# A change to a kernel

A Trainium2 kernel in raw Bass. Each change is traced through the code before it is run; then its result is given, and at the end why.

## The inputs

From the reference program:

~~~python
D_MODEL = 1024
BATCH = 1
SEQ = 256
DEPTH = 2
HEAD_DIM = 64
EPS = 1e-6
SWA_Q_HEADS = 8
SWA_KV_HEADS = 2
SWA_GROUP = SWA_Q_HEADS // SWA_KV_HEADS
WINDOW = 128
BLOCK = 128
SWA_WIDTH = SWA_Q_HEADS * HEAD_DIM
KV_WIDTH = SWA_KV_HEADS * HEAD_DIM
SSM_WIDTH = D_MODEL // 2
SSM_GROUP_CH = 16
SSM_GROUPS = SSM_WIDTH // SSM_GROUP_CH
SSM_STATE = 64
DT_MIN = 0.001
DT_MAX = 0.1
EVEN_IN = SWA_WIDTH + 2 * KV_WIDTH + SSM_WIDTH
EVEN_MIX = SWA_WIDTH + SSM_WIDTH
SB_HEADS = D_MODEL // HEAD_DIM
SB_WIDTH = SB_HEADS * HEAD_DIM
SB_BLOCK = 128
D_FF = -(-8 * D_MODEL // (3 * 256)) * 256
N_EVEN = (DEPTH + 1) // 2
N_ODD = DEPTH // 2
DEPTH_2 = 1
M_HEADS = 4
M_HEAD_DIM = 128
M_WIDTH = M_HEADS * M_HEAD_DIM
CONV_W = 4
CHUNK = 128
A_HEADS = 8
A_HEAD_DIM = 64
A_WIDTH = A_HEADS * A_HEAD_DIM
DIL_PATTERNS = ((128, 1), (512, 4), (2048, 16))
N_BUCKETS = 32
MAX_DISTANCE = 2048
MIX_WIDTH = M_WIDTH + A_WIDTH
IN_COLS = 3 * M_WIDTH + 2 * M_HEADS + 3 * A_WIDTH
PEER_HEADS = 8
def setup_inputs(seed=0):
    out = dict(first_inputs(seed))
    for name, value in second_inputs(seed + 1).items():
        if name != "x":
            out[name + "_2"] = value
    return out
def setup_inputs(seed=0):
    import zlib
    import numpy as np
    out = dict(_drawn_inputs(seed))
    spreads = {}
    factors = {'even_norm': 7.186,
     'q_norm': 8.0,
     'k_norm': 8.0,
     'sinks': 4.777,
     'ssm_a_re': 8.0,
     'ssm_b_re': 3.072,
     'ssm_b_im': 3.118,
     'ssm_c_re': 3.052,
     'ssm_c_im': 3.043,
     'ssm_b_glu': 8.0,
     'odd_norm': 4.078,
     'norm1_g_2': 4.67,
     'conv_b_2': 6.433,
     'ig_b_2': 200.0,
     'mh_norm_g_2': 8.0,
     'skip_m_2': 8.0,
     'qn_g_2': 8.0,
     'kn_g_2': 8.0,
     'norm2_g_2': 8.0,
     'w_query_2': 5.814,
     'sub_keys1_2': 5.986,
     'sub_keys2_2': 5.9,
     'expert_u_2': 6.449,
     'expert_v_2': 5.792}
    for name, (base, spread) in spreads.items():
        noise = np.random.default_rng([zlib.crc32(name.encode()), seed]).standard_normal(out[name].shape)
        drawn = base * np.exp(spread * noise) if base else spread * noise
        out[name] = __import__('jax').numpy.asarray(drawn.astype(out[name].dtype))
    for name, factor in factors.items():
        out[name] = (out[name] * factor).astype(out[name].dtype)
    return out
~~~

## The kernel

This version passes the check below. Parts that the changes do not touch are left out, as marked.

~~~python
from contextlib import ExitStack
import numpy as np
import concourse.bass as bass
from concourse import mybir
P = 128
D = 1024
T = 256
NT = T // P
KC = D // P
RING = 3
UNROLL = 2 * RING
FC = 2816 // P
HD = 64
SG = 16
LC = 4
NB = T // LC
# ... lines 17 to 22 left out
HALF = NE1 // 2
OWN_LOWS = HALF + 2
SHARED_LOWS = (27, 51)
# ... lines 26 to 42 left out
LASTS = [("even", "out", 7), ("mlp0", "down", FC - 1), ("odd", "out", 7), ("mlp1", "down", FC - 1),
         ("mix", "out", 7), ("peer", "v", NE1 - 1)]
STAGE_OF = {"mlp0": 1, "mlp1": 3}
# ... lines 46 to 54 left out
def strip_names():
    names = []
    def mlp(n):
        names.extend([(n, "gate", 0), (n, "up", 0)])
        for c in range(1, FC):
            names.extend([(n, "gate", c), (n, "up", c), (n, "down", c - 1)])
# ... lines 61 to 63 left out
    names += [("even", "out", j) for j in range(4)] + [("even", "glu", j) for j in range(2)]
    names += [("even", "out", j) for j in range(4, 8)]
    mlp("mlp0")
# ... lines 67 to 77 left out
AT = {name: n for n, name in enumerate(STRIPS)}
# ... lines 79 to 82 left out
    at = 0
# ... lines 84 to 93 left out
N_PARAM = _columns(PARAM, [
    ("even_norm", KC), ("mlp0_norm", KC), ("odd_norm", KC), ("mlp1_norm", KC), ("mix_norm", KC),
    ("peer_norm", KC), ("q_norm", 1), ("k_norm", 1), ("sinks", NH), ("a_re", SG), ("a_im", SG),
    ("log_dt", SG), ("ssm_d", 4), ("b_glu", 4), ("conv_w", 16), ("conv_b", 4), ("ig_b", 1),
    ("fg_b", 1), ("mh_norm", MH), ("skip", MH), ("qn", 4), ("kn", 4)])
def build(nc, A, out):
    with ExitStack() as ctx:
        def sb(name, shape, dt=F32):
            return ctx.enter_context(nc.sbuf_tensor(name, shape, dt))
        def sem(name):
            return ctx.enter_context(nc.semaphore(name))
# ... lines 105 to 119 left out
        stat = sb("stat", [P, 8])
        key_at = sb("key_at", [P, 2, T, 2], F16)
        gate2 = sb("gate2", [P, T, 2, 2], F16)
        gate_rest = sb("gate_rest", [P, T])
        iota_b = sb("iota_b", [P, P], F16)
        iota_half = sb("iota_half", [P, 2, 2, HALF], F16)
        ARENA = NE1 * T
        arena = sb("arena", [P, ARENA])
        ps = ctx.enter_context(nc.psum_tensor("ps", [P, 8, 512], F32))
        def k(name, a=0, b=None):
            lo, hi = CONST[name]
            return const[:, lo + a:(hi if b is None else lo + b)]
        def prm(name, a=0, b=None):
            lo, hi = PARAM[name]
            return param[:, lo + a:(hi if b is None else lo + b)]
        class Lay:
            def __init__(self, at=0):
                self.at = at
            def __call__(self, *shape):
                n = int(np.prod(shape))
                assert self.at + n <= ARENA, (self.at, n)
                v = arena[:, self.at:self.at + n]
                self.at += n
                if len(shape) == 2:
                    v = v.rearrange("p (a b) -> p a b", a=shape[0])
                if len(shape) == 3:
                    v = v.rearrange("p (a b c) -> p a b c", a=shape[0], b=shape[1])
                return v
        ident = k("ident")
        ones = k("ones")
        L = Lay()
        e_u = L(4, LC, NB)
        e_qk = L(5, T)
        e_v = L(NT, P)
        e_B = L(2, 4, P)
        e_BC = L(2, 2, SG * 16).rearrange("p a b (c d) -> p a b c d", d=16)
        e_F = L(2, SG, LC * 32).rearrange("p a b (c d) -> p a b c d", d=32)
# ... lines 157 to 162 stand in the diff
        e_sq_at = L.at
        e_sq = L(5, T)
        e_rt = L(5, T)
# ... lines 166 to 171 stand in the diff
        e_h = L(2, 2, 4 * (NB + 1)).rearrange("p a b (c d) -> p a b c d", d=NB + 1)
        e_sm = L(6, 2 * NH)
        e_mark = L.at
        e_X = L(2, LC, SG * 32).rearrange("p a b (c d) -> p a b c d", d=32)
        e_after = L.at
        L.at = e_mark
        e_y = L(4, T)
# ... lines 179 to 184 stand in the diff
        e_Fc = L(2, SG, LC * 16).rearrange("p a b (c d) -> p a b c d", d=16)
        L.at = e_mark
        e_mixT = L(KC, T)
        L = Lay()
        f_silu = L(2, T)
        f_act = L(2, T)
        f_wide = L(2, 2, T)
        L = Lay(2048)
        o_v = L(NT, D)
        o_qT = L(8, T)
        o_kT = L(8, T)
        o_t = L(2, 3 * P)
        o_sp = L(4, 3 * P)
        o_before = L(3 * P)
        o_sp_hi, o_sp_lo = (a.rearrange("p (h b) -> p h b", h=2) for a in (halves_hi, halves_lo))
        o_w0 = L(4, 3 * P)
        o_w = L(4, 3 * P)
        o_mixT = L(KC, T)
        L = Lay(1024)
        m_up = L(4, T + 3)
        m_x_at = L.at
        m_cv = L(4, T)
        m_cs = L(4, T)
        m_x = Lay(m_x_at)(MH, 3 * P)
        m_cT = L(4, T)
        m_sz = L(4, T)
        m_vm = L(NT, 512)
        m_va = L(NT, 512)
        m_qk = L(8, T)
        m_pT_at = L.at
        m_sq = L(8, T)
        m_rt = L(8, T)
        m_PT = Lay(m_pT_at)(NH, 3 * P)
        m_S = L(NH, 3 * P)
        m_bias = L(NH, T)
        m_wqk = L(2, MH, P)
        m_qm = L(MH, T)
# ... lines 222 to 226 left out
        m_hm = Lay(m_d_at)(MH, T)
# ... lines 228 to 231 left out
        act = arena[:, 0:NE1 * T].rearrange("p (e t) -> p e t", t=T)
        L = Lay(FREE_TILES * T)
        keys_s = L(2, D)
        r_q = L(2, T)
        r_sc = L(2 * PH, NT, P)
        r_v = L(NT, 2 * PH, TOPK)
        r_i = L(NT, 2 * PH, TOPK)
        r_if = L(NT, 2 * PH, TOPK)
        r_c = L(2, 256)
        r_vc = L(NT, PH, TOPK)
        r_ic = L(NT, PH, TOPK)
        r_hl = L(2, NT * PH * TOPK)
        r_hlf = L(2, NT * PH * TOPK)
        r_e = L(3, NT * PH * TOPK)
        r_sum = L(1, NT * PH)
        spare = xn[:, :, :].rearrange("p a b -> p (a b)").bitcast(F16).rearrange("p (g b) -> p g b", g=4)
        up_rest = [scale_row, gate_rest[:, :]]
        oh_second = spare[:, :, 0:4 * P]
        oh_gate = spare[:, :, 4 * P:4 * P + 8 * HALF]
        strip_landed = [sem(f"strip_landed{i}") for i in range(RING)]
        part_done = sem("part_done")
        strip_done = sem("strip_done")
        high_ready = sem("high_ready")
        low_ready = sem("low_ready")
        small_in = [sem(f"small_in{i}") for i in range(8)]
        zeroed = sem("zeroed")
        decay4 = sem("decay4")
        decay_rows = sem("decay_rows")
        in_pow = sem("in_pow")
        in_wide = sem("in_wide")
        in_turned = sem("in_turned")
        in_ready = sem("in_ready")
        out_pow = sem("out_pow")
        out_ready = sem("out_ready")
        x_done = sem("x_done")
        x_out = sem("x_out")
        v_turned = sem("v_turned")
        v_out = sem("v_out")
# ... lines 270 to 275 stand in the diff
        scale_wide = sem("scale_wide")
        scale_ready = sem("scale_ready")
        gate_wide = sem("gate_wide")
        up_wide = sem("up_wide")
        gate_scaled = sem("gate_scaled")
        up_scaled = sem("up_scaled")
        hT_high = sem("hT_high")
        hT_low = sem("hT_low")
        mix_high = sem("mix_high")
        mix_low = sem("mix_low")
        a_ready = sem("a_ready")
        a_high = sem("a_high")
        evac = sem("evac")
        silu_ready = sem("silu_ready")
        ff_ready = sem("ff_ready")
        prm_act = sem("prm_act")
        prm_dve = sem("prm_dve")
        sq_ready = sem("sq_ready")
        sq_summed = sem("sq_summed")
        rs_ready = sem("rs_ready")
        rt_wide = sem("rt_wide")
        rt_used = sem("rt_used")
        rt_ready = sem("rt_ready")
        score_done = sem("score_done")
        score_out = sem("score_out")
        shifted = sem("shifted")
        exp_done = sem("exp_done")
        probs = sem("probs")
        prob_scale = sem("prob_scale")
        pT_done = sem("pT_done")
        pT_out = sem("pT_out")
        pv_done = sem("pv_done")
        pv_out = sem("pv_out")
        back = sem("back")
        y_done = sem("y_done")
        y_sum = sem("y_sum")
        y_gelu = sem("y_gelu")
# ... lines 313 to 363 left out
        dve_chain = sem("dve_chain")
        pool_chain = sem("pool_chain")
        out_done = sem("out_done")
        block = ctx.enter_context(nc.Block())
        class Chain:
            def __init__(self, eng, s):
                self.eng, self.s, self.n = eng, s, 0
            def add(self, ins):
                self.n += 1
                ins.then_inc(self.s, 1)
            def wait(self):
                self.eng.wait_ge(self.s, self.n)
            def link(self, ins):
                self.add(ins)
                self.wait()
# ... lines 379 to 395 left out
        def _(sp):
# ... lines 397 to 407 left out
            with sp.Fori(1, rounds) as i:
                for j in range(RING):
                    sp.wait_ge(low_ready, RING * i + (j + 1 - RING))
                    sp.dma_start(ring[:, j, :], A["strips"][RING * i + j]).then_inc(strip_landed[j], 16)
            for n in range(rounds * RING, NS):
                sp.wait_ge(low_ready, n + 1 - RING)
# ... lines 414 to 422 left out
        def _(pe):
# ... lines 424 to 426 left out
            def low_halves(w):
                n, i = w[2:]
                pe.wait_ge(low_ready, n + 1 if i is None else UNROLL * i + (n + 1))
# ... lines 430 to 516 left out
            def rows(w, hi, lo, first, last):
                if last:
                    low_halves(w)
                for a in range(NT):
                    for b in range(2):
# ... lines 522 to 525 left out
                        if last:
                            mm = pe.matmul(o, hi[:, tok], w[1][:, cols], start=False, stop=True)
                        if last and not (a and b):
                            mm.then_inc(part_done, 1)
                if not last:
# ... lines 531 to 542 left out
            def head_sums(sq, chunks, bank):
                for c in range(chunks):
                    mm = pe.matmul(ps[0:16, bank, 0:T], k("head_sel", 16 * c, 16 * c + 16), sq[:, c, :],
# ... lines 546 to 564 left out
            def even():
# ... lines 566 to 574 left out
                def block_in():
                    pe.wait_ge(in_ready, 2 * (LC - 1))
                    pe.wait_ge(evac, nproj[0])
                    for j in range(4):
                        for part in range(2):
                            for t in range(LC):
                                for q in range(4):
                                    lo, at = 32 * q, (2 * j + part) * NB
                                    m = (e_E[lo:lo + 32, part, LC - 2 - t, j, :] if t < LC - 1
                                         else e_B[lo:lo + 32, part, j, :])
                                    mm = pe.matmul(ps[:, 4 + q, at:at + NB], m, e_u[lo:lo + 32, j, t, :],
# ... lines 586 to 602 left out
                def y_at(j, t, n=1):
                    return ps[:, 4 + j % 2, t * NB:(t + n) * NB]
# ... lines 605 to 615 left out
                def y_state(j):
                    pe.wait_ge(back, j + 1)
                    for t in range(LC):
                        for part in range(2):
                            for q in range(4):
                                last = t == LC - 1
                                mm = pe.matmul(y_at(j, t)[32 * q:32 * q + 32], e_F[:, part, 4 * j + q, 0 if last else t + 1, :],
                                               e_h[:, j % 2, part, q, 1:NB + 1] if last
                                               else e_h[:, j % 2, part, q, 0:NB],
                                               start=last and part == 0, stop=(part == 1),
                                               skip_group_check=True)
                    mm.then_inc(y_done, 1)
                def glu(cs):
                    for n in range(2):
                        w = split(AT[("even", "glu", n)])
# ... lines 631 to 697 left out
                glu(range(4))
                out_rows(0, "even", range(4, 8), slots=EVEN_SLOTS)
            def mlp(n, name):
                base = AT[(name, "gate", 0)]
# ... lines 702 to 719 left out
                last = base + 2 + 3 * (FC - 2)
                gate_up(last, 4 + (FC - 1) % 2)
                down(last + 2, FC - 2)
                down(last + 3, FC - 1)
# ... lines 724 to 872 left out
            def peer():
# ... lines 874 to 893 left out
                def up(e, i=None):
# ... lines 895 to 915 left out
                for e in range(UNROLL):
                    up(e)
                with pe.Fori(1, HALF // UNROLL) as i:
                    for e in range(UNROLL):
                        up(e, i)
                rest = HALF // UNROLL * UNROLL
                for e in range(rest, HALF):
                    up(e)
# ... lines 924 to 938 left out
                with pe.Fori(0, HALF // UNROLL) as i:
                    for u in range(UNROLL):
                        up(HALF + u, i)
                        pair_behind(0, u, i)
                for e in range(rest, HALF):
                    up(HALF + e)
# ... lines 945 to 962 left out
            for n, (name, body) in enumerate([("even", even), ("mlp0", lambda: mlp(0, "mlp0")),
# ... lines 964 to 968 left out
        def _(sc):
# ... lines 970 to 989 left out
            def norm(i):
# ... lines 991 to 1020 left out
                if i == 0:
                    high_to(0)
                    small_wait(sc, "param")
                    sc.activation(e_p[:, 0, :], prm("log_dt"), ACT.Exp).then_inc(prm_act, 1)
                    sc.wait_ge(prm_dve, 1)
                    sc.activation(e_p[:, 3, :], e_p[:, 1, :], ACT.Exp).then_inc(prm_act, 1)
                    sc.wait_ge(prm_dve, 2)
                    sc.activation(e_p[:, 9, :], e_p[:, 6, :], ACT.Sin).then_inc(prm_act, 1)
                    sc.activation(e_p[:, 10, :], e_p[:, 7, :], ACT.Sin).then_inc(prm_act, 1)
# ... lines 1030 to 1041 left out
            def even():
# ... lines 1043 to 1101 left out
                sc.activation(e_m[:, :, 1:], e_p[:, 21, :].unsqueeze(2).broadcast_to([P, SG, NB - 1]),
# ... lines 1103 to 1149 left out
                def sigmoid(c):
                    if c % 2 == 0:
                        sc.wait_ge(strip_done, AT[("even", "glu", c // 2)] + 1)
# ... lines 1153 to 1167 left out
            def mlp(n, name):
                base = AT[(name, "gate", 0)]
# ... lines 1170 to 1412 left out
            for n, body in enumerate([even, lambda: mlp(0, "mlp0"), odd, lambda: mlp(1, "mlp1"), mix,
# ... lines 1414 to 1417 left out
        def _(ve):
            ch = Chain(ve, dve_chain)
            def tt(o, a, b, op):
                return ve.tensor_tensor(o, a, b, op)
            def low(n, i=None):
                ve.wait_ge(high_ready, n + 1 if i is None else UNROLL * i + (n + 1))
                tt(w_lo[:, n % RING, :], ring[:, n % RING, :], w_hi[:, n % RING, :].bitcast(F32),
                   ALU.subtract).then_inc(low_ready, 1)
            def mix_split(i, mixT, ns=range(KC), order=range(KC), slots=range(KC)):
                for n in ns:
                    j = order[n]
                    ve.wait_ge(mix_high, KC * i + n + 1)
                    tt(hT_lo[:, slots[j], :], mixT[:, j, :], hT_hi[:, slots[j], :].bitcast(F32),
                       ALU.subtract).then_inc(mix_low, 1)
# ... lines 1432 to 1440 left out
            def norm(i):
# ... lines 1442 to 1445 left out
                def parts():
                    for c in range(KC // 2):
                        ve.wait_ge(hT_high, 4 * i + c + 1)
                        for cc in range(2):
                            j = 2 * c + cc
                            ins = ve.scalar_tensor_tensor(out=hT_lo[:, j, :],
# ... lines 1452 to 1454 left out
                                                          op1=ALU.subtract)
# ... lines 1456 to 1473 left out
            def decay_angles():
                p = lambda n: e_p[:, n, :]
                ve.wait_ge(prm_act, 1)
# ... lines 1477 to 1493 left out
            def bc(a, axis, shape):
                return a.unsqueeze(axis).broadcast_to(shape)
# ... lines 1496 to 1505 left out
            def even():
# ... lines 1507 to 1509 left out
                p = lambda n: e_p[:, n, :]
                ve.wait_ge(prm_act, 4)
# ... lines 1512 to 1516 left out
                ch.wait()
# ... lines 1518 to 1524 left out
                ch.wait()
                ch.add(tt(p(13), p(17), prm("a_re"), ALU.mult))
                ch.add(tt(p(18), p(17), prm("a_im"), ALU.mult))
                ch.add(tt(l2[0], l2[0], p(4), ALU.subtract))
                ch.link(ve.tensor_scalar(l2[1], p(5), 2.0, None, ALU.mult))
                ch.add(tt(p(13), p(13), p(16), ALU.add))
                ch.add(tt(p(14), p(14), p(18), ALU.subtract))
# ... lines 1532 to 1535 left out
                ch.add(tt(l3[0], p(4), p(5), ALU.subtract))
                ch.add(tt(l3[1], p(6), p(7), ALU.add))
                ch.add(tt(p(13), p(13), p(15), ALU.mult))
                ch.link(tt(p(14), p(14), p(15), ALU.mult))
                low(4)
                shape = [P, SG, LC - 1, 16]
                by_chunk = lambda a: a.rearrange("p k c d -> p c k d")
                wide = lambda a: bc(a, 2, shape)
                power = lambda part: e_pw[:, part].rearrange("p k c -> p c k").unsqueeze(3).broadcast_to(shape)
                tmp = [e_tmp[:, n, :].rearrange("p (a b c) -> p a b c", a=SG, b=LC - 1) for n in range(2)]
                br, bi, cr, ci = (e_BC[:, n // 2, n % 2] for n in range(4))
                er, ei = by_chunk(e_Ec[:, 0]), by_chunk(e_Ec[:, 1])
                ch.add(tt(er, wide(br), power(0), ALU.mult))
                ch.link(tt(tmp[0], wide(bi), power(1), ALU.mult))
                ch.add(tt(ei, wide(bi), power(0), ALU.mult))
                tt(er, er, tmp[0], ALU.subtract).then_inc(in_pow, 1)
                low(5)
                ch.link(tt(tmp[1], wide(br), power(1), ALU.mult))
                tt(ei, ei, tmp[1], ALU.add).then_inc(in_pow, 1)
                wr, wi = (bc(p(n), 2, [P, SG, 16]) for n in (13, 14))
                c0, c1 = e_Fc[:, 0, :, 0, :], e_Fc[:, 1, :, 0, :]
                t0, t1 = (tmp[n].rearrange("p a b c -> p (a b c)")[:, 0:T].rearrange(
                    "p (a b) -> p a b", a=SG) for n in range(2))
                ve.wait_ge(in_pow, 2)
                ch.add(tt(c0, cr, wr, ALU.mult))
                ch.add(tt(t0, ci, wi, ALU.mult))
                ch.add(tt(c1, cr, wi, ALU.mult))
                ch.link(tt(t1, ci, wr, ALU.mult))
                ch.add(tt(c0, c0, t0, ALU.subtract))
                ch.link(ve.scalar_tensor_tensor(out=c1, in0=c1, scalar=-1.0, in1=t1, op0=ALU.mult, op1=ALU.subtract))
                low(6)
                f0, f1 = e_Fc[:, 0, :, 1:LC, :], e_Fc[:, 1, :, 1:LC, :]
                ch.add(tt(f0, wide(c0), power(0), ALU.mult))
                ch.link(tt(tmp[0], wide(c1), power(1), ALU.mult))
                ch.add(tt(f1, wide(c1), power(0), ALU.mult))
                tt(f0, f0, tmp[0], ALU.add).then_inc(out_pow, 1)
                low(7)
                invert(1, e_rt[0:16, 0, :])
                ch.link(tt(tmp[1], wide(c0), power(1), ALU.mult))
# ... lines 1575 to 1607 stand in the diff
                        ve.scalar_tensor_tensor(out=e_S[g][:, n, :], in0=ps[:, n, 0:3 * P], scalar=HD ** -0.5,
                                                in1=k("window_mask"), op0=ALU.mult,
                                                op1=ALU.add).then_inc(score_out, 1)
                    ve.wait_ge(score_out, 4 * g + 4)
                    two = lambda i: e_sm[:, i, :].rearrange("p (a h) -> p a h", a=2)[:, :, 4 * g:4 * g + 4]
                    for part, (lo, hi) in enumerate(((0, P), (P, 3 * P))):
                        ch.add(ve.tensor_reduce(two(0)[:, part, :], e_S[g][:, :, lo:hi], AX, ALU.max))
                        if g and part == 0:
                            scale_of(0)
                    ch.wait()
                    sinks = bc(prm("sinks", 4 * g, 4 * g + 4), 1, [P, 2, 4])
                    ch.link(tt(two(0), two(0), sinks, ALU.max))
                    ch.link(tt(two(2), sinks, two(0), ALU.subtract))
                    ve.tensor_scalar(two(4), two(0), -1.0, None, ALU.mult).then_inc(shifted, 1)
                def scale_of(g):
                    ve.wait_ge(exp_done, 9 * (g + 1))
# ... lines 1624 to 1644 stand in the diff
                    if j >= 2:
                        ve.wait_ge(y_done, j - 1)
                    rows = slice(4 * j, 4 * j + 4)
                    both = [P, 2, 4 * NB]
                    cos, sin, m = (a[:, rows, :].rearrange("p a b -> p (a b)") for a in (e_cos, e_sin, e_m))
                    x = e_xin[:, :, rows, :].rearrange("p a c b -> p a (c b)")
                    z, zt = e_z[:, j % 2], e_zt
                    turn0, turn1 = zt[:, 0], zt[:, 1]
                    ch.add(tt(turn0, x, bc(cos, 1, both), ALU.mult))
                    ch.link(tt(turn1, x, bc(sin, 1, both), ALU.mult))
                    ch.add(tt(z[:, 0, :], turn0[:, 0, :], turn1[:, 1, :], ALU.add))
                    ch.link(tt(z[:, 1, :], turn0[:, 1, :], turn1[:, 0, :], ALU.subtract))
                    if j == 0:
                        ve.wait_ge(decay_rows, 1)
                        ve.wait_ge(zeroed, 5)
                    ch.add(ve.tensor_tensor_scan(z[:, 0, :], m, z[:, 0, :], 0.0, ALU.mult, ALU.add))
                    ch.link(ve.tensor_tensor_scan(z[:, 1, :], m, z[:, 1, :], 0.0, ALU.mult, ALU.add))
                    if j == 0:
                        scale_of(1)
                    ch.add(tt(turn0, z, bc(cos, 1, both), ALU.mult))
                    ch.link(tt(turn1, z, bc(sin, 1, both), ALU.mult))
                    h = e_h[:, j % 2]
                    four = lambda a: a.rearrange("p (a b) -> p a b", a=4)
                    ch.add(tt(h[:, 0, :, 1:], four(turn0[:, 0, :]), four(turn1[:, 1, :]), ALU.subtract))
                    tt(h[:, 1, :, 1:], four(turn0[:, 1, :]), four(turn1[:, 0, :]), ALU.add).then_inc(back, 1)
                def y(j):
                    ve.wait_ge(y_done, j + 1)
                    ve.scalar_tensor_tensor(out=e_y[:, j, :], in0=e_u[:, j].rearrange("p s b -> p (s b)"),
                                            scalar=prm("ssm_d", j, j + 1), in1=ps[:, 4 + j % 2, 0:T],
                                            op0=ALU.mult, op1=ALU.add).then_inc(y_sum, 1)
                def y_rest(j):
                    ve.wait_ge(y_high, j + 1)
# ... lines 1677 to 1703 stand in the diff
                       e_y[:, c, :].rearrange("p (s b) -> p s b", s=LC),
                       e_sq[:, c, :].rearrange("p (s b) -> p s b", s=LC), ALU.mult).then_inc(glu_out, 1)
                def gated_low(c):
                    mix_split(0, e_mixT, [4 + c], slots=EVEN_SLOTS)
                gated(0)
                gated(1)
                gated_low(0)
                gated(2)
# ... lines 1712 to 1721 stand in the diff
                    return tt(f_wide[:, part], ps[:, bank, :].rearrange("p (s t) -> p s t", s=2),
                              bc(scale_row, 1, [P, 2, T]), ALU.mult)
                def gate(strip, c, i=None):
                    ve.wait_ge(strip_done, strip + 1 if i is None else UNROLL * i + (strip + 1))
                    scaled(0, 4 + c % 2).then_inc(gate_wide, 1)
                    ve.wait_ge(gate_wide, FC * n + c + 1 if i is None else 2 * i + (FC * n + c + 1))
                    tt(f_silu[:, c % 2, :], f_wide[:, 0, 0, :], f_wide[:, 0, 1, :], ALU.add).then_inc(gate_scaled, 1)
                def combine(strip, c, i=None):
                    at = lambda v: v if i is None else 2 * i + v
                    ve.wait_ge(strip_done, strip + 1 if i is None else UNROLL * i + (strip + 1))
                    scaled(1, 6 + c % 2).then_inc(up_wide, 1)
                    ve.wait_ge(up_wide, at(FC * n + c + 1))
                    tt(f_act[:, c % 2, :], f_wide[:, 1, 0, :], f_wide[:, 1, 1, :], ALU.add).then_inc(up_scaled, 1)
                    ve.wait_ge(up_scaled, at(FC * n + c + 1))
                    ve.wait_ge(silu_ready, at(FC * n + c + 1))
                    tt(f_act[:, c % 2, :], f_silu[:, c % 2, :], f_act[:, c % 2, :],
                       ALU.mult).then_inc(a_ready, 1)
                    ve.wait_ge(a_ready, at(FC * n + c + 1))
                    ve.tensor_copy(a_hi[:, c % 2, :], f_act[:, c % 2, :]).then_inc(a_high, 1)
                    ve.wait_ge(a_high, at(FC * n + c + 1))
                    tt(a_lo[:, c % 2, :], f_act[:, c % 2, :], a_hi[:, c % 2, :].bitcast(F32),
                       ALU.subtract).then_inc(ff_ready, 1)
                ve.wait_ge(low_ready, base + 2)
                low(base + 2)
                take_scale(STAGE_OF[name])
                gate(base, 0)
                combine(base + 1, 0)
                low(base + 3)
                with ve.Fori(0, (FC - 2) // 2) as i:
                    for u in range(2):
                        at = base + 2 + 3 * u
                        gate(at, 1 + u, i)
                        low(at + 2, i)
                        low(at + 3, i)
                        combine(at + 1, 1 + u, i)
                        low(at + 4, i)
                at = base + 2 + 3 * (FC - 2)
                gate(at, FC - 1)
# ... lines 1760 to 1762 left out
            def odd():
# ... lines 1764 to 1780 left out
                def softplus(j):
# ... lines 1782 to 1788 left out
                    ch.link(tt(diagonal(sp), diagonal(sp),
                               diagonal(bc(o_before, 1, [P, 2, 3 * P])), ALU.mult))
# ... lines 1791 to 1794 left out
                    tt(o_sp_lo, sp, o_sp_hi.bitcast(F32),
                       ALU.subtract).then_inc(sp_low, 1)
                def weights(j):
# ... lines 1798 to 1800 left out
                    tt(o_w0[:, slots(j), :], bank_pair(j), bc(k("strict_mask"), 1, [P, 2, 3 * P]),
# ... lines 1802 to 1805 left out
                def out_low(j):
                    if j == 0:
                        ve.wait_ge(low_ready, AT[("odd", "out", 0)])
# ... lines 1809 to 1846 left out
            def mix():
                first = AT[("mix", "if", 0)]
                def lows(*ns):
                    for n in ns:
                        low(first + n)
# ... lines 1852 to 1855 left out
                ch.add(tt(m_bias, m_bias, bc(k("dilated_mask", P, 3 * P), 1, [P, NH, T]), ALU.add))
                ve.wait_ge(low_ready, first + RING)
                lows(3)
                ch.wait()
                ve.wait_ge(gate_act, 1)
                ch.link(ve.scalar_tensor_tensor(out=r[:, 1, :], in0=r[:, 1, :], scalar=0.0, in1=r[:, 2, :],
                                                op0=ALU.min, op1=ALU.subtract))
# ... lines 1863 to 1865 left out
                lows(4)
                ch.wait()
                ch.link(tt(r[:, 3, :], r[:, 0, :], r[:, 6, :], ALU.subtract))
# ... lines 1869 to 1876 left out
                lows(5, 6)
# ... lines 1878 to 1882 left out
                lows(7, 8, 9, 10, 11)
# ... lines 1884 to 1897 left out
                lows(12)
                invert(2, m_rt[0:16, 0, :])
                conv(1)
                lows(13)
                conv(2)
                lows(14)
# ... lines 1904 to 1911 left out
                lows(15, 16)
                ch.wait()
# ... lines 1914 to 1925 left out
                ch.wait()
                ve.tensor_scalar(m_sm[:, 4, :], m_sm[:, 0, :], -1.0, None, ALU.mult).then_inc(shifted, 1)
                lows(17, 18, 19, 20)
# ... lines 1929 to 1932 left out
                lows(21)
                ve.wait_ge(exp_done, 2 + 4 * NH)
                ch.link(ve.reciprocal(m_sm[:, 3, :], m_sm[:, 1, :]))
                for s, at, w in parts:
                    ins = tt(s, s, bc(m_sm[:, 3, at:at + NH], 2, [P, NH, w]), ALU.mult)
# ... lines 1938 to 1940 left out
                lows(22)
# ... lines 1942 to 1958 left out
                lows(23, 24)
# ... lines 1960 to 1962 left out
                lows(25)
                invert(3, r[:, 9, :])
                lows(26)
# ... lines 1966 to 1970 left out
                ch.wait()
# ... lines 1972 to 1979 left out
                lows(27)
                for j in range(4):
                    ve.wait_ge(mix_high, 2 * KC + 4 + j // 2 * 2 + 2)
                    tt(hT_lo[:, 4 + j, :], ps[:, 4 + j // 2, (j % 2) * T:(j % 2 + 1) * T],
                       hT_hi[:, 4 + j, :].bitcast(F32), ALU.subtract).then_inc(mix_low, 1)
                    if j == 1:
                        lows(28)
                lows(29, 30, 31, 32)
            def peer():
# ... lines 1989 to 1995 left out
                for s in range(2 * PH):
# ... lines 1997 to 1999 left out
                    if s % 2:
                        h = s // 2
                        for a in range(NT):
                            ch.link(tt(r_c[:, a, :].rearrange("p (a b) -> p a b", a=TOPK),
                                       bc(r_v[:, a, s - 1, :], 2, [P, TOPK, TOPK]),
                                       bc(r_v[:, a, s, :], 1, [P, TOPK, TOPK]), ALU.add))
# ... lines 2006 to 2009 left out
                tt(g, vc, vc[:, :, 0:1].broadcast_to([P, n, TOPK]), ALU.subtract).then_inc(route_dve, 1)
# ... lines 2011 to 2018 left out
                def beside(ins):
                    ch.add(ins)
                    n = next(shared)
                    ve.wait_ge(low_ready, n)
                    low(n)
                    ch.wait()
# ... lines 2025 to 2027 left out
                iota16 = k("iota", 0, TOPK).unsqueeze(1).unsqueeze(1).broadcast_to(big)
                for a in range(NT):
                    for part in range(2):
                        at = r_hlf[:, part, a * P:(a + 1) * P].rearrange("p (h k) -> p h k", h=PH)
                        keys = r_if[:, a, part:2 * PH:2, :]
                        beside(tt(tmp, at.unsqueeze(3).broadcast_to(big), iota16, ALU.is_equal))
                        beside(tt(tmp, tmp, keys.unsqueeze(2).broadcast_to(big), ALU.mult))
# ... lines 2035 to 2041 left out
                ch.link(tt(g, g, bc(s, 2, [P, n, TOPK]), ALU.mult))
# ... lines 2043 to 2045 left out
                for half in range(2):
                    ch.add(ve.tensor_copy(iota_half[:, half],
                                          bc(k("iota", HALF * half, HALF * (half + 1)), 1, [P, 2, HALF])))
                ve.tensor_copy(key_at.rearrange("p n t d -> p (n t) d"),
                               bc(ps[:, 6, :], 2, [P, 2 * T, 2])).then_inc(gate_free, 1)
                pair = [P, T, 2]
                ch.link(ve.tensor_scalar(gate2[:, :, 0, :], bc(ps[:, 7, 0:T], 2, pair), GATE_UP, None, ALU.mult))
                ve.scalar_tensor_tensor(out=gate_rest[:, :], in0=ps[:, 7, 0:T], scalar=GATE_UP,
                                        in1=gate2[:, :, 0, 0], op0=ALU.mult,
                                        op1=ALU.subtract).then_inc(gate_free, 1)
                ve.wait_ge(gate_free, 2)
                ch.link(ve.tensor_copy(gate2[:, :, 1, :], bc(gate_rest[:, :], 2, pair)))
                def one_hot(half, g, i=None):
                    tok = slice(4 * g, 4 * g + 4) if i is None else bass.ds(4 * UNROLL * i + 4 * g, 4)
                    first, second, gate = [P, 4, HALF, 2], [P, 4, HALF, 2], [P, 8, HALF // 2, 2]
                    rows = oh_gate[:, g % 3]
                    tt(rows.rearrange("p (t c d) -> p t c d", t=4, d=2),
                       bc(iota_half[:, half].rearrange("p s (c d) -> p (s c) d", d=2), 1, first),
                       bc(key_at[:, 0, tok, :], 2, first), ALU.is_equal).then_inc(first_ready, 1)
                    tt(oh_second[:, g % 3].rearrange("p (t c d) -> p t c d", t=4, d=2),
                       bc(iota_b[:, :].rearrange("p (c d) -> p c d", d=2), 1, second),
                       bc(key_at[:, 1, tok, :], 2, second), ALU.is_equal)
# ... lines 2068 to 2070 left out
                    tt(rows, rows, bc(gate2[:, tok, :, :].rearrange("p t s d -> p (t s) d"), 2, gate),
# ... lines 2072 to 2085 left out
                def act_low(e, i=None):
# ... lines 2087 to 2089 left out
                    tt(a_lo[:, e % 2, :], src, a_hi[:, e % 2, :].bitcast(F32),
                       ALU.subtract).then_inc(ff_ready, 1)
                up = AT[("peer", "u", 0)]
                base = AT[("peer", "v", 0)]
                def gates_first(g, i):
                    for n in range(2):
                        low(up + OWN_LOWS + g + n, i)
# ... lines 2097 to 2114 left out
                ve.wait_ge(low_ready, up + OWN_LOWS)
# ... lines 2116 to 2119 left out
                low(up + OWN_LOWS + rest)
                one_hot(0, rest + 1)
                up_add(HALF + rest)
                low(up + OWN_LOWS + rest + 1)
# ... lines 2124 to 2128 left out
                low(up + OWN_LOWS + rest + 2)
# ... lines 2130 to 2133 left out
                act_low(0)
                low(base + 1)
                up_add(NE1 - 1)
                one_hot(1, 0)
                ve.wait_ge(gelu_done, NE1)
                with ve.Fori(0, HALF // UNROLL) as i:
                    for e in range(0, UNROLL, 2):
                        gates_second(e, i)
                act_low(rest + 1)
                low(base + rest + 2)
                one_hot(1, rest + 1)
                act_low(rest + 2)
                low(base + rest + 3)
                one_hot(1, rest + 2)
                apply_gates(1, rest)
                apply_gates(1, rest + 1)
                one_hot(1, rest + 3)
                act_low(rest + 3)
                low(base + rest + 4)
                apply_gates(1, rest + 2)
                apply_gates(1, rest + 3)
                low(base + HALF + 1)
                ve.wait_ge(gate_free, NE1 + 2)
                act_low(HALF)
                half_tiles(ve, HALF, split_next, 2)
                act_low(NE1 - 1)
                residual(len(NORMS))
            for n, body in enumerate([even, lambda: mlp(0, "mlp0"), odd, lambda: mlp(1, "mlp1"), mix,
                                      peer]):
                norm(n)
                body()
        @block.gpsimd
        def _(po):
            ch = Chain(po, pool_chain)
            def low(n, i=None):
                po.wait_ge(high_ready, n + 1 if i is None else UNROLL * i + (n + 1))
                po.tensor_tensor(w_lo[:, n % RING, :], ring[:, n % RING, :],
                                 w_hi[:, n % RING, :].bitcast(F32), ALU.subtract).then_inc(low_ready, 1)
# ... lines 2172 to 2185 stand in the diff
            po.wait_ge(sp_low, 1)
            lows(("odd", "q", 2), ("odd", "k", 7))
            po.wait_ge(low_ready, AT[("mlp1", "gate", 0)])
            lows(("mlp1", "gate", 0), ("mlp1", "up", 0))
            po.wait_ge(low_ready, AT[("mix", "if", 0)])
            lows(("mix", "if", 0), ("mix", "qa", 1))
            base = AT[("peer", "q", 0)]
            po.wait_ge(low_ready, base)
            for n in range(2 * PH):
                low(base + n)
            base = AT[("peer", "u", 0)]
            first, last = SHARED_LOWS
            with po.Fori(0, first // UNROLL) as i:
                for e in range(UNROLL):
                    low(base + e, i)
            for e in range(first // UNROLL * UNROLL, first):
                low(base + e)
            for e in range(first + 1, last, 2):
                po.wait_ge(low_ready, base + e)
                low(base + e)
            for e in range(last, -(-last // UNROLL) * UNROLL):
                low(base + e)
            with po.Fori(-(-last // UNROLL), OWN_LOWS // UNROLL) as i:
                for e in range(UNROLL):
                    low(base + e, i)
def _constants():
    c = np.zeros((P, N_CONST), np.float32)
    def put(name, v):
        c[:v.shape[0], CONST[name][0]:CONST[name][1]] = v
    i, j = np.arange(P)[:, None], np.arange(P)[None, :]
    put("ident", np.eye(P))
    put("ones", np.ones((P, P)))
    put("head_sel", (j % 16 == 2 * (j // 16) + i // HD) * 1.0)
    put("all_sel", np.tile(np.eye(MH).reshape(1, -1), (P, 1)))
    put("neg_tri", (i >= j) * -1.0)
    put("neg_ones", -np.ones((P, P)))
    put("iota", np.broadcast_to(j, (P, P)))
    free = np.zeros((P, P))
# ... lines 2224 to 2239 left out
def _layout(v):
    f = {n: np.asarray(a) for n, a in v.items()}
    strips = np.empty((NS, P, D), np.float32)
    def cols(w, at, rows=D):
# ... lines 2244 to 2254 left out
    for j in range(2):
        put(("even", "glu", j), cols(f["ssm_w_glu"][0], 256 * j + ar(256), 512))
# ... lines 2257 to 2262 left out
    for n in range(2):
        for c in range(FC):
            put((f"mlp{n}", "gate", c), cols(f["ffn_w_gate"][n], P * c + ar(P)))
            put((f"mlp{n}", "up", c), cols(f["ffn_w_up"][n], P * c + ar(P)))
# ... lines 2267 to 2278 left out
    at = {"u": 0, "z": 1024, "qa": 1544, "ka": 2056}
# ... lines 2280 to 2310 left out
    prm("sinks", np.broadcast_to(f["sinks"][0][order], (P, NH)))
# ... lines 2312 to 2315 left out
    ssm_bc = np.zeros((2, HD, 2, 2, SG, 16), np.float32)
    for part, (b, c) in enumerate((("ssm_b_re", "ssm_c_re"), ("ssm_b_im", "ssm_c_im"))):
        bb = f[b][0].reshape(4, 4, 2, HD, 16)
        cc = f[c][0].reshape(SG, 2, 16, HD)
        for g in range(2):
            ssm_b[:, g, :, part, :, g, :] = bb[:, :, g].transpose(1, 3, 0, 2)
            ssm_bc[g, :, 0, part] = bb.reshape(SG, 2, HD, 16)[:, g].transpose(1, 0, 2)
# ... lines 2323 to 2341 left out
~~~

## The check

Each version is built for the chip and then run in the instruction-level simulator with its race detector on. The run must end, and the outputs must be finite and agree with the reference within bounds. A version can fail by a data race, a semaphore race, a deadlock, NaN or inf, wrong values, a read of memory that it has not written, or a refusal by the build. The simulator fills memory that was never written with NaN and refuses most reads of bytes that still belong to an earlier tile.

## Change 1, to the kernel above

~~~diff
--- before.py
+++ after.py
@@ -157,6 +157,7 @@
         e_xin = Lay(L.at)(2, SG, NB)
         e_E = L(2, LC - 1, 4 * P).rearrange("p a b (c d) -> p a b c d", d=P)
         e_K = L(4, LC - 1, P)
+        e_cos_at = L.at
         e_cos = L(SG, NB)
         e_sin = L(SG, NB)
         e_m = L(SG, NB)
@@ -166,6 +167,8 @@
         e_S = [xn[:, :, :].rearrange("p a b -> p (a b)")[:, 0:12 * P].rearrange("p (a b) -> p a b", a=4),
                Lay(e_sq_at)(4, 3 * P)]
         e_p = L(24, SG)
+        e_turn = L(2, SG)
+        e_turn_sq = L(3, SG)
         e_pw = L(2, LC - 1, SG)
         e_z = L(2, 2, 4 * NB)
         e_zt = L(2, 2, 4 * NB)
@@ -179,6 +182,7 @@
         L.at = e_mark = e_after
         e_Ec = L(2, LC - 1, SG * 16).rearrange("p a b (c d) -> p a b c d", d=16)
         e_tmp = L(2, SG * 48)
+        e_spin = Lay(ARENA - 2 * SG * NB // 2)(2, SG * NB // 2)
         L.at = e_mark
         e_PT = L(NH, 3 * P)
         e_mark = L.at
@@ -270,6 +274,7 @@
         lag_done = sem("lag_done")
         lag_ready = sem("lag_ready")
         roots = sem("roots")
+        tables = sem("tables")
         diag_ready = sem("diag_ready")
         x_ready = sem("x_ready")
         turned = sem("turned")
@@ -1575,33 +1580,6 @@
                 tt(f1, f1, tmp[1], ALU.subtract).then_inc(out_pow, 1)
                 ve.wait_ge(out_pow, 2)
                 low(8)
-                def double(old, new):
-                    ch.add(tt(p(4), old[0], old[0], ALU.mult))
-                    ch.add(tt(p(5), old[1], old[1], ALU.mult))
-                    ch.link(tt(p(6), old[0], old[1], ALU.mult))
-                    ch.add(tt(new[0], p(4), p(5), ALU.subtract))
-                    ch.add(ve.tensor_scalar(new[1], p(6), 2.0, None, ALU.mult))
-                ch.add(ve.memset(e_cos[:, :, 0:1], 1.0))
-                ch.add(ve.memset(e_sin[:, :, 0:1], 0.0))
-                double((p(10), p(9)), (p(19), p(20)))
-                ch.wait()
-                double((p(19), p(20)), (p(19), p(20)))
-                ch.wait()
-                def turns(n):
-                    bcos, bsin = bc(p(19), 2, [P, SG, n]), bc(p(20), 2, [P, SG, n])
-                    t0 = e_tmp[:, 0, 0:SG * n].rearrange("p (a b) -> p a b", a=SG)
-                    t1 = e_tmp[:, 1, 0:SG * n].rearrange("p (a b) -> p a b", a=SG)
-                    old_c, old_s = e_cos[:, :, 0:n], e_sin[:, :, 0:n]
-                    new_c, new_s = e_cos[:, :, n:2 * n], e_sin[:, :, n:2 * n]
-                    ch.add(tt(t0, old_s, bsin, ALU.mult))
-                    ch.add(tt(t1, old_s, bcos, ALU.mult))
-                    ch.add(tt(new_c, old_c, bcos, ALU.mult))
-                    ch.link(tt(new_s, old_c, bsin, ALU.mult))
-                    ch.add(tt(new_c, new_c, t0, ALU.subtract))
-                    ch.add(tt(new_s, new_s, t1, ALU.add))
-                    if 2 * n < NB:
-                        double((p(19), p(20)), (p(19), p(20)))
-                    ch.wait()
                 def scores_in(g):
                     for n in range(4):
                         ve.wait_ge(score_done, 4 * g + n + 1)
@@ -1624,21 +1602,15 @@
                     two = lambda i: e_sm[:, i, :].rearrange("p (a h) -> p a h", a=2)[:, :, 4 * g:4 * g + 4]
                     ch.link(tt(two(1), two(1), two(2), ALU.add))
                     ve.reciprocal(two(3), two(1)).then_inc(prob_scale, 1)
-                turns(1)
-                turns(2)
                 low(9)
-                turns(4)
                 head_norm(1, e_qk, [(c, prm("q_norm")) for c in range(4)] + [(4, prm("k_norm"))], 1)
-                turns(8)
                 small_wait(ve, "const")
                 scores_in(0)
-                turns(16)
                 scores_in(1)
-                low(10)
-                turns(32)
                 def ssm(j):
                     if j == 0:
                         ve.wait_ge(x_out, 4)
+                        ve.wait_ge(tables, 1)
                     else:
                         ch.wait()
                         ve.wait_ge(back, j)
@@ -1677,27 +1649,21 @@
                     tt(hT_lo[:, j, :], e_y[:, j, :], hT_hi[:, j, :].bitcast(F32),
                        ALU.subtract).then_inc(y_low, 1)
                 ssm(0)
-                low(11)
                 ssm(1)
                 y(0)
                 for j in range(4):
                     ve.wait_ge(mix_high, j // 2 * 2 + 2)
                     tt(hT_lo[:, EVEN_SLOTS[j], :], ps[:, 6 + j // 2, (j % 2) * T:(j % 2 + 1) * T],
                        hT_hi[:, EVEN_SLOTS[j], :].bitcast(F32), ALU.subtract).then_inc(mix_low, 1)
-                low(12)
                 ssm(2)
                 y(1)
                 y_rest(0)
-                low(AT[("even", "out", 3)])
                 ssm(3)
-                low(AT[("even", "glu", 0)])
                 y(2)
                 y(3)
                 y_rest(1)
-                low(AT[("even", "glu", 1)])
                 y_rest(2)
                 y_rest(3)
-                low(AT[("even", "out", 4)])
                 def gated(c):
                     ve.wait_ge(glu_sig, c + 1)
                     tt(e_mixT[:, 4 + c, :].rearrange("p (b s) -> p s b", s=LC),
@@ -1712,10 +1678,7 @@
                 gated_low(1)
                 gated(3)
                 gated_low(2)
-                low(AT[("even", "out", 5)])
                 gated_low(3)
-                low(AT[("even", "out", 6)])
-                low(AT[("even", "out", 7)])
             def mlp(n, name):
                 base = AT[(name, "gate", 0)]
                 def scaled(part, bank):
@@ -2172,14 +2135,47 @@
             def lows(first, last):
                 for n in range(AT[first], AT[last] + 1):
                     low(n)
+            def turn_tables():
+                tt = po.tensor_tensor
+                turn, sq = e_turn, e_turn_sq
+                both = arena[:, e_cos_at:e_cos_at + 2 * SG * NB].rearrange("p (a c b) -> p a c b", a=2, c=SG)
+                wide = lambda a, n: a.unsqueeze(1).unsqueeze(3).broadcast_to([P, 2, SG, n])
+                def double(old):
+                    ch.add(tt(sq[:, 0:2, :], old, old, ALU.mult))
+                    ch.link(tt(sq[:, 2, :], old[:, 0, :], old[:, 1, :], ALU.mult))
+                    ch.add(tt(turn[:, 0, :], sq[:, 0, :], sq[:, 1, :], ALU.subtract))
+                    ch.link(tt(turn[:, 1, :], sq[:, 2, :], sq[:, 2, :], ALU.add))
+                ch.add(po.memset(both[:, 0, :, 0:1], 1.0))
+                ch.add(po.memset(both[:, 1, :, 0:1], 0.0))
+                po.wait_ge(prm_act, 4)
+                ch.add(po.tensor_copy(turn[:, 0, :], e_p[:, 10, :]))
+                ch.link(po.tensor_copy(turn[:, 1, :], e_p[:, 9, :]))
+                double(turn)
+                double(turn)
+                n = 1
+                while n < NB:
+                    old, new = both[:, :, :, 0:n], both[:, :, :, n:2 * n]
+                    spin = e_spin[:, :, 0:SG * n].rearrange("p a (c b) -> p a c b", c=SG)
+                    ch.add(tt(new, old, wide(turn[:, 0, :], n), ALU.mult))
+                    ch.link(tt(spin, old, wide(turn[:, 1, :], n), ALU.mult))
+                    ch.add(tt(new[:, 0], new[:, 0], spin[:, 1], ALU.subtract))
+                    last = tt(new[:, 1], new[:, 1], spin[:, 0], ALU.add)
+                    n *= 2
+                    if n < NB:
+                        ch.link(last)
+                        double(turn)
+                    else:
+                        ch.wait()
+                        last.then_inc(tables, 1)
             po.memset(e_K[:, :, :, :], 0.0).then_inc(zeroed, 1)
             po.memset(e_F[:, :, :, :, :], 0.0).then_inc(zeroed, 1)
             po.memset(e_h[:, :, :, :, 0:1], 0.0).then_inc(zeroed, 1)
             po.memset(e_m[:, :, 0:1], 0.0).then_inc(zeroed, 1)
             po.wait_ge(diag_ready, NT)
             po.memset(e_X[:, :, :, :, :], 0.0).then_inc(zeroed, 1)
-            po.wait_ge(low_ready, AT[("mlp0", "gate", 0)])
-            lows(("mlp0", "gate", 0), ("mlp0", "up", 0))
+            turn_tables()
+            po.wait_ge(low_ready, AT[("even", "out", 0)])
+            lows(("even", "out", 0), ("mlp0", "up", 0))
             po.wait_ge(low_ready, AT[("odd", "v", 0)])
             lows(("odd", "v", 0), ("odd", "v", 7))
             lows(("odd", "q", 0), ("odd", "k", 1))
~~~

### Trace

1. The diff, in its order.
 - `e_cos_at = L.at` records the arena column where `e_cos` starts.
 - `e_turn` (2×16 words) and `e_turn_sq` (3×16 words) come after `e_p` and push all later pieces up by 80 words.
 - `e_spin` takes 2×512 words at `ARENA - 2 * SG * NB // 2`, through its own `Lay`.
 - A semaphore `tables` is added.
 - VectorE loses `double`, `turns`, the cos/sin memsets and calls, and `low(10)`, `low(11)`, `low(12)` and the named lows up to `("even","out",7)`. `ssm(0)` gains `ve.wait_ge(tables, 1)`.
 - GpSimd gains `turn_tables()` and takes the lows from `("even","out",0)` on.

2. Is the arithmetic of the tables the same? Formerly (p10, p9) was doubled twice, giving four times the angle. Now `turn` is a copy of p10 and p9 and `double(turn)` runs twice. For each n, `new = old * cos` and `spin = old * sin` on both halves; then `new[:,0] -= spin[:,1]` gives c·cos − s·sin, and `new[:,1] += spin[:,0]` gives s·cos + c·sin. The trips are n = 1, 2, 4, 8, 16, 32, filling columns 1, 2–3, and so on to 32–63; after 32, n = 64 is not below NB and the loop ends. Values agree, provided the omitted lines leave p9 and p10 alone; the old code read them even later.

3. Is the chain inside `turn_tables` closed on GpSimd? The Trainium skill says consecutive Pool instructions are no barrier between cores, so waits matter where data crosses partitions, and the simulator's race detector may want them anyway. In `double`, the squares and the product are linked before `turn` is overwritten. In the loop, `ch.link` after `spin` covers the `new` product too, since the chain counts both. For n < 64, `ch.link(last)` covers the subtraction before the next trip reads it as `old`. The two memsets are covered by the link on the second copy.

4. Does `tables` cover the last subtraction? For n = 32 the code calls `ch.wait()` after `last` is issued, then `last.then_inc(tables, 1)`. The subtraction on `new[:,0]` precedes `last` in the queue. Every core finishes its share of the subtraction before its share of `last`, since the skill describes each core as starting the next instruction after finishing its share, and completion needs all eight. The increment therefore implies both are done. This closes.

5. Are the strip lows moved consistently? The removed sequence 10, 11, 12, out 3, glu 0, glu 1, out 4 to 7 matches the list order `out` 0–3, `glu` 0–1, `out` 4–7 with `AT[("even","out",0)] = 10`. `low(9)` stays on VectorE. GpSimd waits `low_ready` ≥ 10, that is strips 0–9 finished, then does 10 to `("mlp0","up",0)`. VectorE's `mlp` waits `low_ready, base + 2`, which follows. No increment is doubled or lost.

6. Can that wait for ever? `turn_tables` needs only `prm_act` ≥ 4 from ScalarE, whose Sin activations wait for `prm_dve`, not for a low above 9. `tables` comes before GpSimd's wait at 10. VectorE reaches `low(9)` before `ssm(0)`. No cycle is visible.

7. Where does `e_spin` lie? With SG = 16, LC = 4, NB = 64, NH = 8, P = 128, T = 256, the even layout adds up in words: `e_u` 1024, `e_qk` 1280, `e_v` 256, `e_B` 1024, `e_BC` 1024, `e_F` 4096, to 8704. `e_E` 3072 and `e_K` 1536 reach 13312, so `e_cos_at` = 13312; three tables reach 16384. `e_sq` and `e_rt` reach 18944, `e_p` 19328, the new 80 words 19408, `e_pw` 19504, `e_z` 20528, `e_zt` 21552, `e_h` (1040) 22592, `e_sm` (96) 22688. `e_X` 4096 gives `e_after` = 26784.

8. From 26784, `e_Ec` 1536 and `e_tmp` 1536 reach 29856; `e_PT` = 8·384 = 3072 spans the same words, and `e_mark` becomes 29856. `e_Fc` = 2·16·64 = 2048 words runs 29856 to 31904.

9. What is ARENA? NE1·T, with NE1 = 2·HALF. The definition is left out, but `k("iota", HALF * half, HALF * (half + 1))` is meant to read a 128-column constant, and `spare` has 1024 halves per group, exactly `4 * P + 8 * HALF` at HALF = 64. The tail calls `rest` to `rest + 3` agree: 64 = 60 + 4. So NE1 = 128 and ARENA = 32768. `e_spin` then starts at 31744, and `spin[0]` occupies 31744–32255.

10. So `e_Fc` words 31744–31903 are also `e_spin`. Offset 1888 in `e_Fc` is part 1, row 13 from its second half, and rows 14 and 15. Even before the 80-word shift the end would be 31824, still inside. Are those words live? VectorE writes them as `c1` and `f1` (`tt(f1, f1, tmp[1], ALU.subtract).then_inc(out_pow, 1)`) and reads `c1` back in `wide(c1)`. GpSimd writes `spin[:, 0:16]` already at n = 1, and at n = 16 covers all 160.

11. Does anything order them? GpSimd's waits before the first `spin` write are `diag_ready` ≥ NT, `prm_act` ≥ 4 and its own chain. VectorE's `even()` also starts its work on `prm_act` 4 and writes `e_Fc` later. GpSimd never waits on `out_pow` or on any reader of `e_Fc`, and VectorE does not wait for `tables` until `ssm(0)`, after all `e_Fc` writes. The lines that raise `diag_ready` are left out; it already gated the `e_X` zeroing, and its count NT suggests the start of the norm. `zeroed` 5 follows the `e_X` memset and precedes all of `turn_tables`, so it orders nothing here.

12. `e_mixT` (29856–31904) shares the same tail, but chunk 7 is written by `gated(3)` on VectorE after `ssm(0)` has met `tables`. That overlap closes; the one with `e_Fc` does not.

13. Weighing: the tables' arithmetic, the chain and the moved lows hold. The unordered overlap of `e_spin` with the tail of `e_Fc` stands on the printed layout. Values could also be spoiled, but two engines writing the same words with no wait are met first, so a data race is forecast. The remaining doubt is the unseen source of `diag_ready`.

Verdict before the run: it fails with a data race (chance of passing: 8 in 100).

### Result

The version failed with a data race.

~~~text
RaceCondition: Single-core race (core 0)
WRITE(arena) without proper synchronization with prior op READ(arena) which is Pool instruction #42, but this WRITE is only synchronized with Pool instructions through #4.
Prior Instruction I-9916 :  PL TensorTensor out=[dt.float32@arena_set+14340:[[32768, 128], [64, 16], [1, 4]]] in=[dt.float32@arena_set+14340:[[32768, 128], [64, 16], [1, 4]], dt.float32@arena_set+31744:[[32768, 128], [1, 64]]] op=AluOpType.add  update:S[pool_chain]++1
Current Instruction I-7476 : DVE TensorTensor out=[dt.float32@arena_set+30880:[[32768, 128], [64, 16], [1, 16]]] in=[dt.float32@arena_set+4096:[[32768, 128], [1, 256]], dt.float32@arena_set+19168:[[32768, 128], [1, 16], [0, 16]]] op=AluOpType.mult  update:S[dve_chain]++1
~~~

## Trying a fix

Steps 10 and 11 found this fault: Pool #42 reads `e_spin` at 31744, while VectorE's `tt(c1, cr, wi, ALU.mult)` writes `e_Fc` from 30880 to 31855, synchronized only through #4. The products need 1024 words idle until `tables`; `e_zt` has exactly that.

~~~diff
--- before.py
+++ after.py
@@ -183,5 +183,5 @@
         e_Ec = L(2, LC - 1, SG * 16).rearrange("p a b (c d) -> p a b c d", d=16)
         e_tmp = L(2, SG * 48)
-        e_spin = Lay(ARENA - 2 * SG * NB // 2)(2, SG * NB // 2)
+        e_spin = e_zt.rearrange("p a b c -> p a (b c)")
         L.at = e_mark
         e_PT = L(NH, 3 * P)
~~~

`e_zt` is 2×2×256 words, so the view is 2×512 and leaves `e_Fc` and `e_mixT` alone. Its printed uses are in `ssm`, behind `ve.wait_ge(tables, 1)`, whose increment follows the last reads of `e_spin`. No space is added. The doubts are a left-out early use of `e_zt`, and an ordering that VectorE formerly had through the waits in its removed lows; the second weighs more. Chance of passing: 72 in 100.

The patched version failed with a data race.

~~~text
RaceCondition: Single-core race (core 0)
WRITE(arena) without proper synchronization with prior op READ(arena) which is Pool instruction #26, but this WRITE is only synchronized with Pool instructions through #9.
Prior Instruction I-9892 :  PL TensorTensor out=[dt.float32@arena_set+14337:[[32768, 128], [64, 16]]] in=[dt.float32@arena_set+14337:[[32768, 128], [64, 16]], dt.float32@arena_set+20528:[[32768, 128], [1, 16]]] op=AluOpType.add  update:S[pool_chain]++1
Current Instruction I-5672 : ACT Activation wait:S[strip_done]>=6 out=[dt.float32@arena_set+20528:[[32768, 128], [1, 256]]] in=[dt.float32@ps_set+2560:[[4096, 128], [1, 256]], 0, 1, 0] func=ActivationFunctionType.Copy  update:S[evac]++1
~~~

### A second try, on top of the first

The first fault, the overlap with `e_Fc`, is gone from the message, but the patch chose a busy home: a ScalarE Copy writes 256 words at 20528, the start of `e_zt`, and knows Pool only through #9, while Pool #26 reads `e_spin` there. The Copy is likely an evacuation in a left-out line, so `e_zt` is not idle before `ssm`. The printed even layout ends at 31904, where `e_Fc` and `e_mixT` end, so only 864 words remain up to 32768, against 1024 for the trip n = 32. A repair has to need less and stay above 31904. Products for at most `NB // 4` = 16 columns take 2·16·16 = 512 words, 32256 to 32767; n = 32 then runs as two pieces, the first linked before the second reuses `e_spin`.

~~~diff
--- before.py
+++ after.py
@@ -183,5 +183,5 @@
         e_Ec = L(2, LC - 1, SG * 16).rearrange("p a b (c d) -> p a b c d", d=16)
         e_tmp = L(2, SG * 48)
-        e_spin = e_zt.rearrange("p a b c -> p a (b c)")
+        e_spin = Lay(ARENA - 2 * SG * NB // 4)(2, SG * NB // 4)
         L.at = e_mark
         e_PT = L(NH, 3 * P)
@@ -2155,10 +2155,14 @@
                 n = 1
                 while n < NB:
-                    old, new = both[:, :, :, 0:n], both[:, :, :, n:2 * n]
-                    spin = e_spin[:, :, 0:SG * n].rearrange("p a (c b) -> p a c b", c=SG)
-                    ch.add(tt(new, old, wide(turn[:, 0, :], n), ALU.mult))
-                    ch.link(tt(spin, old, wide(turn[:, 1, :], n), ALU.mult))
-                    ch.add(tt(new[:, 0], new[:, 0], spin[:, 1], ALU.subtract))
-                    last = tt(new[:, 1], new[:, 1], spin[:, 0], ALU.add)
+                    m = min(n, NB // 4)
+                    for at in range(0, n, m):
+                        old, new = both[:, :, :, at:at + m], both[:, :, :, n + at:n + at + m]
+                        spin = e_spin[:, :, 0:SG * m].rearrange("p a (c b) -> p a c b", c=SG)
+                        ch.add(tt(new, old, wide(turn[:, 0, :], m), ALU.mult))
+                        ch.link(tt(spin, old, wide(turn[:, 1, :], m), ALU.mult))
+                        ch.add(tt(new[:, 0], new[:, 0], spin[:, 1], ALU.subtract))
+                        last = tt(new[:, 1], new[:, 1], spin[:, 0], ALU.add)
+                        if at + m < n:
+                            ch.link(last)
                     n *= 2
                     if n < NB:
~~~

No printed piece of the even layout reaches 32256, so both overlaps close. The pieces fill columns 32–47 and 48–63 from 0–15 and 16–31, and each last addition is counted once: the first by `ch.link`, the second by `tables`. The remaining risk is another fault behind these two, such as an ordering that the lows removed from VectorE supplied; that keeps the chance well short of certain. Chance of passing: 75 in 100.

The patched version passed the check.

The pass confirms that 512 words at 32256 and the split trip n = 32, tested together, end both reported races; the patched version was not run on a chip. The patch cures the fault and keeps the whole change, at the price of four more instructions and two more waits in `turn_tables`. That no left-out line uses words 32256 to 32767 while GpSimd fills the tables rests on the pass, not on the printed code. The first try guessed from printed uses alone that `e_zt` was idle. The second says "stay above 31904", but `key_at` and `gate2`, 512 words each with printed uses only in `peer`, lie outside the arena, and words shared with another piece would also do where semaphores order the uses.

## Why change 1 failed

The deciding rule is in the Trainium skill's architecture overview: engines run in parallel, and access by two of them to the same memory with no semaphore between them is a hazard. Before the change, `turns` kept its products in `e_tmp`, and VectorE both used that scratch and wrote `e_Fc`, ordered by its own waits.

The first try met the same rule at another address. The wait for `tables` protects `e_zt` only from VectorE's uses in `ssm`. It does not order ScalarE, which writes the same words earlier. A home for the scratch has to be free of every other engine's uses while GpSimd fills the tables, or semaphores have to order those uses with GpSimd's.

On a chip, either overlap could corrupt the tables or the data of the other engine.

The trace in hindsight. Steps 9 to 11 decided it and hold: 9 gave the size of the arena, 10 located the overlap and 11 found no wait across it. The 32768 row pitch in the message confirms ARENA. The 160 shared words, their full cover first at n = 16 and the end of 31824 before the shift all recount.

Step 9 inferred ARENA from left-out definitions, and step 11 guessed at `diag_ready`. The result settles the first, and shows that whatever raises `diag_ready` does not put the reported VectorE write behind the Pool read. The trace did not single out the trip n = 4 against the `c1` write. Step 13 expected two engines' writes to be met first, while the message pairs a read by GpSimd with a write by VectorE. Its steps 2, 4, 5 and 6, on the arithmetic, the count of `tables`, the moved lows and the absence of a cycle, agree with the pass of the patched version.

To carry over. When work moves to another engine with scratch in a shared arena, compute the end of every piece live at that time and look for a wait between that engine's use of any shared words and each other engine's use. Printed uses alone do not show that a piece is idle when lines are left out.
